# A change to a kernel

A Trainium2 kernel in raw Bass. Each change is traced through the code before it is run; then its result is given, and at the end why.

## The inputs

From the reference program:

~~~python
D_MODEL = 2048
BATCH = 1
SEQ = 512
DEPTH = 1
CHUNK = 64
W_A = D_MODEL // 2
W_B = D_MODEL // 2
D_MIX = W_A + W_B
H_A = 8
D_K = W_A // H_A
D_V = W_A // H_A
CONV_WIDTH = 31
N_IN = 4 * W_A + 3 * W_B
EPS = 1e-6
LB_FLOOR = 1e-30
kernel_name = "hgrn2_conformer_hybrid_trunk"
_drawn_inputs = setup_inputs
def setup_inputs(seed: int = 0) -> dict:
    key = jax.random.key(seed)
    ks = jax.random.split(key, 12)
    f32 = jnp.float32
    x = jax.random.normal(ks[0], (BATCH, SEQ, D_MODEL), f32)
    pre_norm_g = 1.0 + 0.05 * jax.random.normal(ks[1], (DEPTH, D_MODEL), f32)
    post_norm_g = 1.0 + 0.05 * jax.random.normal(ks[2], (DEPTH, D_MODEL), f32)
    w_in = jax.random.normal(ks[3], (DEPTH, D_MODEL, N_IN), f32) * D_MODEL ** -0.5
    lb_logits = 0.5 * jax.random.normal(ks[4], (DEPTH, W_A), f32)
    hg_norm_g = 1.0 + 0.05 * jax.random.normal(ks[5], (DEPTH, D_V), f32)
    dw_kernel = jax.random.normal(ks[6], (DEPTH, CONV_WIDTH, W_B), f32) * CONV_WIDTH ** -0.5
    dw_bias = 0.02 * jax.random.normal(ks[7], (DEPTH, W_B), f32)
    conv_ln_g = 1.0 + 0.05 * jax.random.normal(ks[8], (DEPTH, W_B), f32)
    conv_ln_b = 0.02 * jax.random.normal(ks[9], (DEPTH, W_B), f32)
    w_out = jax.random.normal(ks[10], (DEPTH, D_MIX, D_MODEL), f32) * D_MIX ** -0.5
    return {"x": x, "pre_norm_g": pre_norm_g, "post_norm_g": post_norm_g, "w_in": w_in,
            "lb_logits": lb_logits, "hg_norm_g": hg_norm_g, "dw_kernel": dw_kernel,
            "dw_bias": dw_bias, "conv_ln_g": conv_ln_g, "conv_ln_b": conv_ln_b, "w_out": w_out}
def setup_inputs(seed=0):
    import zlib
    import numpy as np
    out = dict(_drawn_inputs(seed))
    spreads = {}
    factors = {'dw_bias': 3.836, 'conv_ln_g': 2.777, 'conv_ln_b': 7.651}
    for name, (base, spread) in spreads.items():
        noise = np.random.default_rng([zlib.crc32(name.encode()), seed]).standard_normal(out[name].shape)
        drawn = base * np.exp(spread * noise) if base else spread * noise
        out[name] = __import__('jax').numpy.asarray(drawn.astype(out[name].dtype))
    for name, factor in factors.items():
        out[name] = (out[name] * factor).astype(out[name].dtype)
    return out
~~~

## The kernel

This version passes the check below. Parts that the changes do not touch are left out, as marked.

~~~python
from contextlib import ExitStack
import concourse.bass as bass
from concourse import mybir
def build_layer(nc, x, pre_norm_g, post_norm_g, w_in, lb_logits, hg_norm_g, dw_kernel, dw_bias,
                conv_ln_g, conv_ln_b, w_out, out):
    fp32, fp32r, i8 = mybir.dt.float32, mybir.dt.float32r, mybir.dt.int8
    ALU, ACT, AX = mybir.AluOpType, mybir.ActivationFunctionType, mybir.AxisListType
    ds = bass.ds
    P = 128
    _, T, D = x.shape
    W_A = lb_logits.shape[1]
    W_B = dw_bias.shape[1]
    TAPS = dw_kernel.shape[1]
    H = W_A // P
    J = W_B // P
    KT = D // P
    HK = KT // 2
    TT = T // P
    UW = HK * P
    RING = 4
    EPS, LB_FLOOR = 1e-6, 1e-30
    Q_SCALE = float(P) ** -0.5
    LN2_50 = 34.657359027997264
    WARM = 24
    AHEAD = 2
    CONV_T, HEAD_T = 3, 4
    CONV_U, HEAD_U = 2 * CONV_T, 2 * HEAD_T
    N_HEAD = J * CONV_U
    N_OUT = N_HEAD + H * HEAD_U
    CHUNKS = D // 512
    OUT_U = (W_A + W_B) // (2 * P)
    N_END = N_OUT + CHUNKS * OUT_U
    COL_Q, COL_F, COL_V, COL_GA = 0, W_A, 2 * W_A, 3 * W_A
    COL_U, COL_UG, COL_GB = 4 * W_A, 4 * W_A + W_B, 4 * W_A + 2 * W_B
    CONV_COLS = (COL_UG, COL_U)
    HEAD_COLS = (COL_F, COL_Q, COL_GB, COL_GA)
    VW = 2 * P
    VK = UW // VW
    LEVELS = {0: 64, 1: 32, 4: 4}
    MID_K, MID_Q = 2, 3
    WHOLE = 2
    RUN, GROUP = 8, 32
    GROUPS = P // GROUP
    MID_W = [GROUP - RUN * (i + 1) for i in range(3)]
    MID_AT = [GROUPS * sum(MID_W[:i]) for i in range(4)]
    MID = MID_AT[3]
    NEAR = 3 * P // 2
    NEAR_COPIES = 4
    MID_COPIES = 6
    COPIES = NEAR_COPIES + WHOLE + MID_COPIES + 1
    FOUR_MASK, TWO_MASK, NEAR_MASK = MID, MID + P // 2, MID + P
    HALF = T // 2
    PAIRS = [0, 1, 2] + [H // 2 + q for q in range(J // 2)] + [3]
    MIX_AT = [2 * q + r for q in PAIRS for r in range(2)]
    ctx = ExitStack()
    with ctx:
        def sb(name, shape, dt=fp32):
            return ctx.enter_context(nc.sbuf_tensor(name, shape, dt))
        def sems(names):
            return [ctx.enter_context(nc.semaphore(n)) for n in names.split()]
        h_hi = sb("h_hi", [P, KT * T], fp32r)
        h_lo = sb("h_lo", [P, KT * T], fp32r)
        w_raw = sb("w_raw", [P, RING * UW])
        w_hi = sb("w_hi", [P, RING * UW], fp32r)
        w_lo = sb("w_lo", [P, RING * UW], fp32r)
        mix = sb("mix", [P, KT * T])
        gates = sb("gates", [P, J * T])
        work = sb("work", [P, 20 * T + HALF])
        def part(n, k=1):
            return work[:, n * T:(n + k) * T]
        t1, t2, t3, t4 = (part(n) for n in range(4))
# ... lines 72 to 75 left out
        SQ_U = 6
# ... lines 77 to 79 left out
        PADW = TAPS - 1 + T
# ... lines 81 to 83 left out
        gcol = work[:, T:T + KT]
        stage = work[:, 4 * T:4 * T + 3 * P]
        ident = sb("ident", [P, P])
# ... lines 87 to 91 left out
        NPAR = TAPS + 4
        par = sb("par", [P, NPAR * J + 1])
        par3 = par[:, 0:NPAR * J].rearrange("p (n j) -> p n j", j=J)
        HGC = NPAR * J
# ... lines 96 to 100 left out
        ebl = sb("ebl", [P, TT])
        ssq = sb("ssq", [P, TT * CHUNKS])
        rst = sb("rst", [P, 2 * TT])
        epsb = sb("epsb", [P, 1])
        EPSB = epsb[:, 0:1]
        near_mask = mask[:, NEAR_MASK:]
        banks = ctx.enter_context(nc.psum_tensor("banks", [P, 8 * 512], fp32))
        def bank(n, k=1):
            return banks[:, n * 512:(n + k) * 512]
        def x_banks(tt):
            return bank(0, 4) if tt == 1 else bank(4, 4)
        def x_half(tt, half):
            return mix[:, tt * D + half * UW:tt * D + (half + 1) * UW].rearrange("p (k t) -> p k t", t=P)
        def h_half(h, tt, half):
            return h[:, :].rearrange("p (k t) -> p k t", t=T)[:, half * HK:(half + 1) * HK, tt * P:(tt + 1) * P]
        LV0, LV1, XB, OB = bank(4), bank(5), bank(6), bank(7)
        (x_in0, x_in1, x_in2, x_in3, gain_in, par_in, res_in, stored) = sems(
            "x_in0 x_in1 x_in2 x_in3 gain_in par_in res_in stored")
        x_in = [x_in0, x_in1, x_in2, x_in3]
        raw_in = sems("raw_in0 raw_in1 raw_in2 raw_in3")
        (hi_done, lo_done, unit_done) = sems("hi_done lo_done unit_done")
        (pool_c, ident_ready, masks_ready, par_t, par_ready, lb_v, lb_s) = sems(
            "pool_c ident_ready masks_ready par_t par_ready lb_v lb_s")
        (gain_t, gain_col, eps_ready, x_ss, x_rst, x_scaled, x_tr, x_norm, x_hi, x_lo) = sems(
            "gain_t gain_col eps_ready x_ss x_rst x_scaled x_tr x_norm x_hi x_lo")
        (ug_s, ug_taken, glu_ready, u_taken, gb_taken, tap_ready, tap_done, ysum_done) = sems(
            "ug_s ug_taken glu_ready u_taken gb_taken tap_ready tap_done ysum_done")
        (mean_done, cen_done, csq_done, vacc_done, var_done, lnr_s) = sems(
            "mean_done cen_done csq_done vacc_done var_done lnr_s")
        (ln_x, ln_v, ln_s, ln_sig) = sems("ln_x ln_v ln_s ln_sig")
        (gate_taken, gate_s, gate_ls, gate_sig, gate_ready) = sems(
            "gate_taken gate_s gate_ls gate_sig gate_ready")
        (hc_ready, f_s, f_v, f_la, key_ready, q_taken, v_taken) = sems(
            "hc_ready f_s f_v f_la key_ready q_taken v_taken")
# ... lines 135 to 143 left out
        def cut(t, m, odd):
            return t.rearrange("p (g two m) -> p g two m", two=2, m=m)[:, :, odd, :]
        def mid(t, i, blocks=TT):
            t = t.rearrange("p (c x) -> p c x", c=blocks)[:, :, MID_AT[i]:MID_AT[i + 1]]
            return t.rearrange("p c (g w) -> p c g w", g=GROUPS)
        def after(t, i, blocks=TT):
            return t.rearrange("p (c g x) -> p c g x", c=blocks, g=GROUPS)[:, :, :, RUN * (i + 1):]
        def runs(t, m):
            return t.rearrange("p (g m) -> p g m", m=m)
        def every_block(m, blocks=TT):
            return m.rearrange("p (one t) -> p one t", one=1).broadcast_to([P, blocks, m.shape[1]])
        def out_parts(tt):
            w = 512 if tt == TT - 1 else D
            return [(a, a + w) for a in range(0, D, w)]
        def run_pairs(m):
            return [(2 * m * r, m * r) for r in range(P // (2 * m))]
        def held(eng, value):
            return value if isinstance(value, int) else eng.to_reg(value)
        @block.sync
        def _(sp):
            def load_unit(n, slot, src, width):
                sp.dma_start(w_raw[:, slot * UW:(slot + 1) * UW].rearrange("p (k c) -> p k c", c=width),
                             src.rearrange("(k p) c -> p k c", p=P)).then_inc(raw_in[slot], 16)
            def in_unit(n, slot, half, col):
                load_unit(n, slot, w_in[0, half * UW:(half + 1) * UW, ds(col, P)], P)
            def conv_loads(i, first=False):
                for r in range(2):
                    for s in range(CONV_U):
                        m = CONV_U * r + s
                        n = 2 * CONV_U * i + m
                        if first and m == 2:
                            x_load(2)
                            x_load(3)
                        if first and m == RING:
                            par_loads()
                        if not (first and m < RING):
                            cut_before = held(sp, n - RING + 1)
                            sp.wait_ge(raw_in[m % RING], 16)
                            sp.wait_ge(lo_done, cut_before)
                        if s < 4:
                            in_unit(n, m % RING, s % 2, CONV_COLS[s // 2] + (2 * i + r) * P)
                        else:
                            k = VK * (2 * r + s - 4)
                            load_unit(n, m % RING, w_in[0, k * P:(k + VK) * P, ds(COL_V + i * VW, VW)], VW)
            def x_load(tt):
                sp.dma_start(mix[:, tt * D:(tt + 1) * D], x[0, tt * P:(tt + 1) * P, :]).then_inc(x_in[tt], 16)
            def par_loads():
                dwr = dw_kernel[0].rearrange("w (j c) -> (w j) c", c=P)
                R1 = TAPS * J - P
                sp.dma_start(stage[:, 0:P], dwr[0:P, :]).then_inc(par_in, 16)
                sp.dma_start(stage[0:R1, P:2 * P], dwr[P:TAPS * J, :]).then_inc(par_in, 16)
                sp.dma_start(stage[R1:R1 + J, P:2 * P], dw_bias[0].rearrange("(j c) -> j c", c=P)).then_inc(par_in, 16)
                for n, v in enumerate((conv_ln_g, conv_ln_b, lb_logits)):
                    sp.dma_start(stage[n * J:(n + 1) * J, 2 * P:3 * P], v[0].rearrange("(j c) -> j c", c=P)).then_inc(par_in, 16)
                sp.dma_start(stage[3 * J:3 * J + 1, 2 * P:3 * P], hg_norm_g).then_inc(par_in, 16)
            x_load(0)
            x_load(1)
# ... lines 201 to 203 left out
            with sp.Fori(0, H) as h:
                for u in range(HEAD_U):
                    n = N_HEAD + HEAD_U * h + u
                    cut_before = held(sp, n - RING + 1)
                    sp.wait_ge(raw_in[u % RING], 16)
                    sp.wait_ge(lo_done, cut_before)
                    in_unit(n, u % RING, u % 2, HEAD_COLS[u // 2] + h * P)
            with sp.Fori(0, CHUNKS) as c:
                for s in range(OUT_U):
                    n = N_OUT + OUT_U * c + s
                    cut_before = held(sp, n - RING + 1)
                    sp.wait_ge(raw_in[s % RING], 16)
                    sp.wait_ge(lo_done, cut_before)
                    load_unit(n, s % RING, w_out[0, 2 * P * PAIRS[s]:2 * P * (PAIRS[s] + 1), ds(c * 512, 512)], 512)
            parts = 0
            for tt in range(TT):
                for a, b in out_parts(tt):
                    parts += 1
                    sp.wait_ge(y_out, parts)
                    sp.dma_start(out[0, tt * P:(tt + 1) * P, a:b], mix[:, tt * D + a:tt * D + b]).then_inc(stored, 16)
            sp.wait_ge(stored, 16 * parts)
        @block.gpsimd
        def _(pool):
            g = nc.gpsimd
            count = [0]
            def link(ins):
                count[0] += 1
                ins.then_inc(pool_c, 1)
                pool.wait_ge(pool_c, count[0])
            link(g.memset(ones[:], 1.0))
            link(g.memset(ident[:], 1.0))
            g.affine_select(out=ident[:], in_=ident[:], pattern=[[-1, P]], compare_op=ALU.is_equal,
                            fill=0.0, base=0, channel_multiplier=1).then_inc(ident_ready, 1)
            link(g.memset(mask[:], 1))
            def lo_unit(n, s):
                pool.wait_ge(hi_done, n + 1)
                a = slice(s * UW, (s + 1) * UW)
                g.tensor_tensor(w_lo[:, a], w_raw[:, a], w_hi[:, a].bitcast(fp32), ALU.subtract).then_inc(lo_done, 1)
            def mask_step(n, second):
                if n < 3:
                    w = mask[:, MID_AT[n]:MID_AT[n + 1]].rearrange("p (g w) -> p g w", g=GROUPS)
                    first, then = [[-GROUP, GROUPS], [0, MID_W[n]]], [[GROUP, GROUPS], [0, MID_W[n]]]
                    low, base = -RUN * n, RUN * (n + 1) - 1
                elif n < 5:
                    m, at = ((4, FOUR_MASK), (2, TWO_MASK))[n - 3]
                    w = mask[:, at:at + P // 2].rearrange("p (g m) -> p g m", m=m)
                    first, then = [[-2 * m, P // (2 * m)], [0, m]], [[2 * m, P // (2 * m)], [0, m]]
                    low, base = 0, m - 1
                else:
                    w = near_mask.rearrange("p (g m) -> p g m", m=2)
                    first, then = [[-2, P // 2], [0, 2]], [[2, P // 2], [1, 2]]
                    low, base = 0, 0
                if not second:
                    return g.affine_select(out=w, in_=w, pattern=first, compare_op=ALU.is_ge, fill=0.0, base=low,
                                           channel_multiplier=1)
                return g.affine_select(out=w, in_=w, pattern=then, compare_op=ALU.is_ge, fill=0.0, base=base,
                                       channel_multiplier=-1)
            PEEL = 3
            for n in range(PEEL * RING):
                lo_unit(n, n % RING)
                if 4 <= n < 10:
                    link(mask_step(n - 4, False))
                    link(mask_step(n - 4, True))
            g.memset(probs, 0.0).then_inc(masks_ready, 1)
            with pool.Fori(PEEL, N_END // RING) as i:
                for s in range(RING):
                    lo_unit(RING * i + s, s)
        @block.scalar
        def _(act):
            A = nc.scalar.activation
            def hi_unit(n, slot, q, first=False, squares=None):
                act.wait_ge(raw_in[slot], 16 * (q + 1))
                if squares is not None:
                    act.wait_ge(norm_done, squares)
                if not first:
                    act.wait_ge(unit_done, n - RING + 1)
                a = slice(slot * UW, (slot + 1) * UW)
                A(w_hi[:, a], w_raw[:, a], ACT.Copy).then_inc(hi_done, 1)
            def softplus_of_abs(src, tmp, sem, base):
                A(tmp, src, ACT.Abs).then_inc(sem, 1)
                act.wait_ge(sem, base + 1)
                A(tmp, tmp, ACT.Exp, scale=-1.0).then_inc(sem, 1)
                act.wait_ge(sem, base + 2)
                A(tmp, tmp, ACT.Ln, bias=1.0).then_inc(sem, 1)
            nc.scalar.preload_act_table_set("natural_log_exp_and_others")
            act.dma_start(grow, pre_norm_g[0].rearrange("(k c) -> k c", c=P)).then_inc(gain_in, 16)
            def x_stats(tt):
                act.wait_ge(x_in[tt], 16)
                A(gates[:, 0:D], mix[:, tt * D:(tt + 1) * D], ACT.Square, accum_out=ssq[:, tt:tt + 1]).then_inc(x_ss, 1)
                act.wait_ge(x_ss, 2 * tt + 1)
                A(rst[:, tt:tt + 1], ssq[:, tt:tt + 1], ACT.Ln, scale=1.0 / D, bias=EPSB).then_inc(x_ss, 1)
                act.wait_ge(x_ss, 2 * tt + 2)
                A(rst[:, tt:tt + 1], rst[:, tt:tt + 1], ACT.Exp, scale=-0.5).then_inc(x_rst, 1)
            def x_hi_part(tt, half):
                act.wait_ge(x_norm, 2 * tt + half + 1)
                A(h_half(h_hi, tt, half), x_half(tt, half), ACT.Copy).then_inc(x_hi, 1)
            act.wait_ge(eps_ready, 1)
            x_stats(0)
            x_stats(1)
            hi_unit(0, 0, 0, first=True)
            x_hi_part(0, 0)
            hi_unit(1, 1, 0, first=True)
            x_hi_part(0, 1)
            x_hi_part(1, 0)
            x_hi_part(1, 1)
            x_stats(2)
            hi_unit(2, 2, 0, first=True)
            x_stats(3)
            hi_unit(3, 3, 0, first=True)
            for tt in (2, 3):
                x_hi_part(tt, 0)
                x_hi_part(tt, 1)
            act.wait_ge(lb_v, 1)
            A(lbw[:, 0:H], lbw[:, 0:H], ACT.Exp).then_inc(lb_s, 1)
            act.wait_ge(lb_v, 5)
            A(lbp[:, 0:H], lbw[:, H:2 * H], ACT.Ln, scale=-1.0, bias=1.0).then_inc(lb_s, 1)
            A(lbw[:, 3 * H:4 * H], lbw[:, 2 * H:3 * H], ACT.Ln).then_inc(lb_s, 1)
            def take_v(i):
                act.wait_ge(unit_done, 2 * CONV_U * (i + 1))
                A(mix[:, ds(2 * i * T, 2 * T)].rearrange("p (a c k) -> p c a k", a=2, k=P),
                  bank(4, TT).rearrange("p (c n) -> p c n", n=512)[:, :, 0:VW].rearrange("p c (a k) -> p c a k", k=P), ACT.Copy).then_inc(v_taken, 1)
            def conv_channel(i, r, first):
                j = 2 * i + r
# ... lines 327 to 345 left out
            def ln_square(j):
                act.wait_ge(cen_done, J)
                if j >= 2:
                    act.wait_ge(vacc_done, j - 1)
                A((t1, t2)[j % 2], mix[:, (H + j) * T:(H + j + 1) * T], ACT.Square).then_inc(csq_done, 1)
            def ln_rstd():
                act.wait_ge(var_done, 1)
                A(lnr, bank(3), ACT.Ln, scale=1.0 / W_B, bias=EPSB).then_inc(lnr_s, 1)
                act.wait_ge(lnr_s, 1)
                A(lnr, lnr, ACT.Exp, scale=-0.5).then_inc(lnr_s, 1)
            def ln_tile(j, s):
                if s == 0:
                    act.wait_ge(gb_taken, j + 1)
                    act.wait_ge(ln_v, 7 * j + 2)
                    A(t3, t1, ACT.Abs).then_inc(ln_s, 1)
                    A(t4, gates[:, ds(j * T, T)], ACT.Abs).then_inc(ln_s, 1)
                    act.wait_ge(ln_s, 4 * j + 2)
                    A(part(2, 2), part(2, 2), ACT.Exp, scale=-1.0).then_inc(ln_s, 1)
                    act.wait_ge(ln_s, 4 * j + 3)
                    A(part(2, 2), part(2, 2), ACT.Ln, bias=1.0).then_inc(ln_s, 1)
                if s == 1:
                    act.wait_ge(ln_v, 7 * j + 5)
                    A(t3, t3, ACT.Exp).then_inc(ln_sig, 1)
            def own(h, u, first):
                base = N_HEAD + HEAD_U * h
                if u == 2:
                    act.wait_ge(unit_done, base + 2)
                    if not first:
                        act.wait_ge(head_done, h - 1) if not isinstance(h, int) or h > 1 else None
                    softplus_of_abs(bank(0), t1, f_s, 3 * h)
                if u == 3:
                    act.wait_ge(f_v, 8 * h + 2)
                    if not first:
                        act.wait_ge(kdec_ready, h)
                        act.wait_ge(qdec_ready, h)
                    A(key, t3, ACT.Exp, scale=-1.0, bias=hcur[:, 0:1]).then_inc(key_ready, 1)
                    A(t1, t2, ACT.Abs, bias=hcur[:, 2:3]).then_inc(f_la, 1)
                    act.wait_ge(f_la, 3 * h + 1)
                    A(t1, t1, ACT.Exp, scale=-1.0).then_inc(f_la, 1)
# ... lines 385 to 448 left out
            def head_step(h, u, q0, squares=None):
                base = N_HEAD + HEAD_U * h
                hi_unit(base + u + AHEAD, (u + AHEAD) % RING, q0 + (u + AHEAD) // RING,
                        squares=squares if u == SQ_U + 1 else None)
# ... lines 453 to 460 left out
            def head_rest(h, first):
                for u in range(HEAD_U):
                    head_step(h, u, N_HEAD // RING + 2 * h, squares=h)
                    if first and u == 0:
                        ln_rstd()
                    late(h - 1, u, first)
                    own(h, u, False)
                    if u in (4, 5):
                        ln_tile(h - 1, u - 4)
# ... lines 470 to 472 left out
            def mix_hi(at):
                m = MIX_AT[at]
                act.wait_ge(unit_done, N_OUT - 1 if at < HK else N_OUT)
                if m < H:
                    act.wait_ge(head_done, m + 1)
                else:
                    act.wait_ge(ln_v, 7 * (m - H + 1))
                A(h_hi[:, at * T:(at + 1) * T], mix[:, m * T:(m + 1) * T], ACT.Copy).then_inc(mhi_done, 1)
            def take_sq(c, tt):
                if c < CHUNKS - 1:
                    act.wait_ge(y_taken, TT * c + tt + 1)
                else:
                    act.wait_ge(y_mm, (TT - 1) * c + tt + 1)
                if c:
                    act.wait_ge(y_sq, TT * (c - 1) + tt + 1)
                A(part(tt), bank(4 * (c % 2) + tt), ACT.Square, accum_out=ssq[:, tt * CHUNKS + c:tt * CHUNKS + c + 1]).then_inc(y_sq, 1)
            def out_hi(c, s):
                n = N_OUT + OUT_U * c + s + AHEAD
                if n < N_END:
                    hi_unit(n, n % RING, n // RING)
            for at in range(6):
                mix_hi(at)
            for s in range(OUT_U):
# ... lines 496 to 504 left out
                if s == 5:
                    act.dma_start(gates[:, 0:D], post_norm_g[0].partition_broadcast(P)).then_inc(gain_in, 16)
            for c in range(1, CHUNKS):
                for s in range(OUT_U):
                    out_hi(c, s)
                    if c == 1 and s == 0:
                        act.wait_ge(mlo_done, KT)
                        for tt in range(TT):
                            act.dma_start(work[:, 4 * T + tt * D:4 * T + (tt + 1) * D], x[0, tt * P:(tt + 1) * P, :]).then_inc(res_in, 16)
                    if s in (1, 2):
                        take_sq(c - 1, 2 * s - 2)
                        take_sq(c - 1, 2 * s - 1)
            for tt in range(TT):
                take_sq(CHUNKS - 1, tt)
                act.wait_ge(y_ssum, tt + 1)
                A(rst[:, tt:tt + 1], rst[:, TT + tt:TT + tt + 1], ACT.Ln, scale=1.0 / D, bias=EPSB).then_inc(y_rs, 1)
                act.wait_ge(y_rs, 2 * tt + 1)
                A(rst[:, tt:tt + 1], rst[:, tt:tt + 1], ACT.Exp, scale=-0.5).then_inc(y_rs, 1)
        @block.vector
        def _(dve):
            V = nc.vector
            V.memset(epsb[:], EPS).then_inc(eps_ready, 1)
            V.memset(apad[0][:, 0:TAPS - 1], 0.0)
            V.memset(apad[1][:, 0:TAPS - 1], 0.0)
            def x_scale(tt):
                dve.wait_ge(x_rst, tt + 1)
                for half in range(2):
                    a = mix[:, tt * D + half * UW:tt * D + (half + 1) * UW]
                    V.tensor_scalar(a, a, rst[:, tt:tt + 1], None, ALU.mult).then_inc(x_scaled, 1)
            def x_gain(tt, half):
                dve.wait_ge(x_tr, 2 * tt + half + 1)
                g = gcol[:, half * HK:(half + 1) * HK].rearrange("p (k one) -> p k one", one=1)
                V.tensor_tensor(x_half(tt, half),
                                x_banks(tt)[:, half * UW:(half + 1) * UW].rearrange("p (k t) -> p k t", t=P),
                                g.broadcast_to([P, HK, P]), ALU.mult).then_inc(x_norm, 1)
            def x_lo_part(tt, half):
                dve.wait_ge(x_hi, 2 * tt + half + 1)
                V.tensor_tensor(h_half(h_lo, tt, half), x_half(tt, half), h_half(h_hi, tt, half).bitcast(fp32),
                                ALU.subtract).then_inc(x_lo, 1)
            dve.wait_ge(ident_ready, 1)
            V.tensor_copy(ones_r[:, :], ones[:, :])
            dve.wait_ge(gain_t, 1)
            V.tensor_copy(gcol, bank(0)[:, 0:KT]).then_inc(gain_col, 1)
            dve.wait_ge(gain_col, 1)
            x_scale(0)
            x_gain(0, 0)
            x_scale(1)
            x_gain(0, 1)
            x_gain(1, 0)
            x_gain(1, 1)
            for half in range(2):
                x_lo_part(0, half)
                x_lo_part(1, half)
            x_scale(2)
            x_scale(3)
            for tt in (2, 3):
                x_gain(tt, 0)
                x_gain(tt, 1)
                x_lo_part(tt, 0)
                x_lo_part(tt, 1)
            dve.wait_ge(par_t, 1)
            V.tensor_copy(par[:, :], bank(2)[:, 0:NPAR * J + 1]).then_inc(par_ready, 1)
            dve.wait_ge(par_ready, 1)
            lgt = par3[:, TAPS + 3, :]
            V.tensor_tensor(lbw[:, 0:H], lgt, lgt, ALU.subtract).then_inc(lb_v, 1)
            dve.wait_ge(lb_s, 1)
            V.reciprocal(lbw[:, H:2 * H], lbw[:, 0:H]).then_inc(lb_v, 1)
            dve.wait_ge(lb_v, 2)
            V.tensor_tensor(lbw[:, 0:H], lbw[:, 0:H], lbw[:, H:2 * H], ALU.mult).then_inc(lb_v, 1)
            dve.wait_ge(lb_v, 3)
            V.tensor_tensor(lbw[:, H:2 * H], lbw[:, 0:H], lbw[:, 0:H], ALU.subtract).then_inc(lb_v, 1)
            dve.wait_ge(lb_v, 4)
            V.tensor_scalar(lbw[:, 2 * H:3 * H], lbw[:, H:2 * H], LB_FLOOR, 2.0 ** 50, ALU.max, ALU.mult).then_inc(lb_v, 1)
            dve.wait_ge(lb_s, 3)
            V.tensor_scalar(lbp[:, H:2 * H], lbw[:, 3 * H:4 * H], LN2_50, None, ALU.subtract).then_inc(lb_v, 1)
            dve.wait_ge(lb_v, 6)
            V.tensor_tensor(lbp[:, 2 * H:3 * H], lbp[:, 0:H], lbp[:, H:2 * H], ALU.subtract).then_inc(lb_v, 1)
            def conv_taps(j, r, a, b):
                acc = bank(2 + r)
                tp = tap[:, r * (TAPS + 1):(r + 1) * (TAPS + 1)]
                for w in range(a, b):
                    src = apad[r][:, w:w + T]
                    if w == 0:
                        V.tensor_scalar(acc, src, tp[:, 0:1], tp[:, TAPS:TAPS + 1], ALU.mult, ALU.add).then_inc(tap_done, 1)
                    else:
                        dve.wait_ge(tap_done, TAPS * j + w)
                        dst = acc if w < TAPS - 1 else mix[:, ds((H + j) * T, T)]
                        V.scalar_tensor_tensor(dst, src, tp[:, w:w + 1], acc, ALU.mult, ALU.add).then_inc(tap_done, 1)
            def add_to_sum(j, first):
                dve.wait_ge(tap_done, TAPS * (j + 1))
                y = mix[:, ds((H + j) * T, T)]
                if first:
                    V.tensor_copy(lnr, y).then_inc(ysum_done, 1)
                else:
                    dve.wait_ge(ysum_done, j)
                    V.tensor_tensor(lnr, lnr, y, ALU.add).then_inc(ysum_done, 1)
            def finish_conv(j, r, s, first):
                a, b = ((11, 17), (17, 23), (23, 27), (27, TAPS))[s]
                conv_taps(j, r, a, b)
                if s == 3:
                    add_to_sum(j, first)
            def conv_channel(j, r, first, second):
                for s in range(CONV_U):
                    if s == 2:
                        dve.wait_ge(ug_s, 3 * (j + 1))
                        V.scalar_tensor_tensor(glu, bank(0), 0.0, glu, ALU.min, ALU.subtract).then_inc(ug_taken, 1)
                    if s < 4 and not first:
                        finish_conv(j - 1, 1 - r, s, second)
                    if s == 4:
                        dve.wait_ge(glu_ready, j + 1)
                        dve.wait_ge(unit_done, CONV_U * j + 4)
                        V.tensor_tensor(apad[r][:, TAPS - 1:], bank(1), glu, ALU.mult).then_inc(u_taken, 1)
                        V.tensor_copy(tap[:, r * (TAPS + 1):(r + 1) * (TAPS + 1)], par3[:, 0:TAPS + 1, j]).then_inc(tap_ready, 1)
                        dve.wait_ge(u_taken, j + 1)
# ... lines 619 to 627 left out
            def centre():
                dve.wait_ge(mean_done, 1)
                for j in range(J):
                    y = mix[:, (H + j) * T:(H + j + 1) * T]
                    V.scalar_tensor_tensor(y, bank(2), -1.0 / W_B, y, ALU.mult, ALU.add).then_inc(cen_done, 1)
            def add_squares(j0, j1):
                for j in range(j0, j1):
                    dve.wait_ge(csq_done, j + 1)
                    sq = (t1, t2)[j % 2]
                    if j:
                        dve.wait_ge(vacc_done, j)
                        V.tensor_tensor(t3, t3, sq, ALU.add).then_inc(vacc_done, 1)
                    else:
                        V.tensor_copy(t3, sq).then_inc(vacc_done, 1)
# ... lines 642 to 728 left out
            def level_times(h, a, b, odd, what):
                for n in range(a, b):
                    dve.wait_ge(lev_e, 8 * h + n + 1)
                    if n in LEVELS:
                        m = LEVELS[n]
                        V.tensor_tensor(cut(lev[n], m, odd), cut(lev[n], m, odd), cut(what, m, odd), ALU.mult)
                    elif n == MID_K and not odd:
                        V.tensor_tensor(lev[n], lev[n], what, ALU.mult)
                    elif n == MID_Q and odd:
                        for i in range(3):
                            V.tensor_tensor(mid(lev[n], i), mid(lev[n], i), after(what, i), ALU.mult)
# ... lines 740 to 778 left out
            def late(g, u, first, last=False):
# ... lines 780 to 805 left out
                if u == SQ_U and not last:
                    dve.wait_ge(osq_hi, g + 1)
                    V.tensor_tensor(sq_lo, t4, sq_hi.bitcast(fp32), ALU.subtract).then_inc(osq_done, 1)
                if u == 7:
                    dve.wait_ge(rs_s, 2 * (g + 1))
                    V.tensor_tensor(t1, OB, t1, ALU.mult).then_inc(on_done, 1)
                    dve.wait_ge(on_done, g + 1)
                    dve.wait_ge(gate_ready, g + 1)
                    V.scalar_tensor_tensor(mix[:, ds(g * T, T)], t1, par[:, HGC:HGC + 1], sgate, ALU.mult, ALU.mult).then_inc(head_done, 1)
            for u in range(HEAD_U):
                if u < 4:
# ... lines 817 to 823 left out
            def head_rest(h, first):
                for u in range(HEAD_U):
                    late(h - 1, u, first)
                    if u in (4, 5, 6):
                        ln_tile(h - 1, u - 4, first)
                    own(h, u, False)
# ... lines 830 to 832 left out
            def mix_lo(at):
                m = MIX_AT[at]
                dve.wait_ge(mhi_done, at + 1)
                a = slice(at * T, (at + 1) * T)
                V.tensor_tensor(h_lo[:, a], mix[:, m * T:(m + 1) * T], h_hi[:, a].bitcast(fp32), ALU.subtract).then_inc(mlo_done, 1)
            def take_y(c, tt):
                if c == CHUNKS - 1:
                    dve.wait_ge(y_sq, TT * c + tt + 1)
                elif tt < TT - 1:
                    dve.wait_ge(y_mm, (TT - 1) * c + tt + 1)
                else:
                    dve.wait_ge(unit_done, N_OUT + OUT_U * (c + 1))
                V.tensor_tensor(mix[:, tt * D + c * 512:tt * D + (c + 1) * 512], bank(4 * (c % 2) + tt),
                                gates[:, c * 512:(c + 1) * 512], ALU.mult).then_inc(y_taken, 1)
            for at in range(6):
                mix_lo(at)
            for s in range(OUT_U):
# ... lines 850 to 852 left out
                for at in {1: (6, 7, 8, 9), 2: (10, 11), 3: (12,), 5: (13, 14), 7: (15,)}.get(s, ()):
                    mix_lo(at)
            dve.wait_ge(gain_in, 32)
            for c in range(CHUNKS - 1):
                for tt in range(TT):
                    take_y(c, tt)
            dve.wait_ge(res_in, 16 * TT)
            for tt in range(TT):
                dve.wait_ge(y_sq, TT * (CHUNKS - 1) + tt + 1)
                V.tensor_reduce(rst[:, TT + tt:TT + tt + 1], ssq[:, tt * CHUNKS:(tt + 1) * CHUNKS], AX.X, ALU.add).then_inc(y_ssum, 1)
                take_y(CHUNKS - 1, tt)
                dve.wait_ge(y_rs, 2 * (tt + 1))
                dve.wait_ge(y_taken, TT * (CHUNKS - 1) + tt + 1)
                for a, b in out_parts(tt):
                    y = mix[:, tt * D + a:tt * D + b]
                    V.scalar_tensor_tensor(y, y, rst[:, tt:tt + 1], work[:, 4 * T + tt * D + a:4 * T + tt * D + b],
                                           ALU.mult, ALU.add).then_inc(y_out, 1)
        @block.tensor
        def _(pe):
            mm = nc.tensor.matmul
            pe.wait_ge(ident_ready, 1)
            for _ in range(WARM):
                nc.tensor.transpose(OB[:, 0:P], ident[:, :], ident[:, :])
            pe.wait_ge(gain_in, 16)
            nc.tensor.transpose(bank(0)[:, 0:KT], grow, ident[0:KT, 0:KT]).then_inc(gain_t, 1)
            def x_transposes(tt, read):
                if read:
                    pe.wait_ge(x_norm, read)
                for k in range(KT):
                    if k % HK == 0:
                        pe.wait_ge(x_scaled, 2 * tt + k // HK + 1)
                    ins = nc.tensor.transpose(x_banks(tt)[:, k * P:(k + 1) * P],
                                              mix[:, tt * D + k * P:tt * D + (k + 1) * P], ident[:, :])
                    if k % HK == HK - 1:
                        ins.then_inc(x_tr, 1)
            def project_half(n, th):
                b, half = n // 2, n % 2
                v = slice(th * T // 2, (th + 1) * T // 2)
                pe.wait_ge(x_hi, 4 * th + half + 3)
                pe.wait_ge(lo_done, n + 1)
                for lo in range(2):
                    if lo:
                        pe.wait_ge(x_lo, 2 * half + 2 if th == 0 else 2 * TT)
                    for k in range(HK):
                        kt = half * HK + k
                        wh = w_hi[:, n * UW + k * P:n * UW + (k + 1) * P]
                        wl = w_lo[:, n * UW + k * P:n * UW + (k + 1) * P]
                        hh, hl = h_hi[:, kt * T:(kt + 1) * T][:, v], h_lo[:, kt * T:(kt + 1) * T][:, v]
                        if lo:
                            ins = mm(bank(b)[:, v], wh, hl, start=False, stop=kt == KT - 1)
                        else:
                            mm(bank(b)[:, v], wh, hh, start=kt == 0, stop=False)
                            mm(bank(b)[:, v], wl, hh, start=False, stop=False)
                if th:
                    ins.then_inc(unit_done, 1)
            x_transposes(0, 0)
            pe.wait_ge(gain_col, 1)
            x_transposes(1, 0)
            pe.wait_ge(x_norm, 4)
            project_half(0, 0)
            project_half(1, 0)
            x_transposes(2, 2)
            project_half(2, 0)
            x_transposes(3, 6)
            pe.wait_ge(par_in, 16 * 7)
            last = 3 * J + 1
            nc.tensor.transpose(bank(2)[:, 0:P], stage[:, 0:P], ident[:, :])
            nc.tensor.transpose(bank(2)[:, P:2 * P], stage[:, P:2 * P], ident[:, :])
            nc.tensor.transpose(bank(2)[:, 2 * P:2 * P + last], stage[0:last, 2 * P:3 * P], ident[0:last, 0:last]).then_inc(par_t, 1)
            project_half(3, 0)
            for n in range(RING):
                project_half(n, 1)
            def project(n, slot, half, b):
                pe.wait_ge(lo_done, n + 1)
                for k in range(HK):
                    kt = half * HK + k
                    wh = w_hi[:, slot * UW + k * P:slot * UW + (k + 1) * P]
                    wl = w_lo[:, slot * UW + k * P:slot * UW + (k + 1) * P]
                    hh, hl = h_hi[:, kt * T:(kt + 1) * T], h_lo[:, kt * T:(kt + 1) * T]
                    mm(bank(b), wh, hh, start=kt == 0, stop=False)
                    mm(bank(b), wh, hl, start=False, stop=False)
                    ins = mm(bank(b), wl, hh, start=False, stop=kt == KT - 1)
                ins.then_inc(unit_done, 1)
            def project_values(n, slot, vu):
                pe.wait_ge(lo_done, n + 1)
                for tt in range(TT):
                    o = bank(4 + tt)[:, 0:VW]
                    for k in range(VK):
                        a = slice((VK * vu + k) * T + tt * P, (VK * vu + k) * T + (tt + 1) * P)
                        w = slice(slot * UW + k * VW, slot * UW + (k + 1) * VW)
                        mm(o, h_hi[:, a], w_hi[:, w], start=vu == 0 and k == 0, stop=False)
                        mm(o, h_hi[:, a], w_lo[:, w], start=False, stop=False)
                        ins = mm(o, h_lo[:, a], w_hi[:, w], start=False, stop=vu == 3 and k == VK - 1)
                ins.then_inc(unit_done, 1)
# ... lines 947 to 1053 left out
            def out_products(c, s, tt):
                for k in range(2):
                    a = slice((2 * s + k) * T + tt * P, (2 * s + k) * T + (tt + 1) * P)
                    w = slice((s % RING) * UW + k * 512, (s % RING) * UW + (k + 1) * 512)
                    o = bank(4 * (c % 2) + tt)
                    mm(o, h_hi[:, a], w_hi[:, w], start=s == 0 and k == 0, stop=False)
                    mm(o, h_hi[:, a], w_lo[:, w], start=False, stop=False)
                    ins = mm(o, h_lo[:, a], w_hi[:, w], start=False, stop=s == OUT_U - 1 and k == 1)
                return ins
# ... lines 1063 to 1088 left out
_INS = ["x", "pre_norm_g", "post_norm_g", "w_in", "lb_logits", "hg_norm_g", "dw_kernel", "dw_bias",
        "conv_ln_g", "conv_ln_b", "w_out"]
def kernel(**inputs):
# ... lines 1092 to 1096 left out
    for name in _INS:
        a = np.ascontiguousarray(inputs[name])
        arrays[f"in_{name}"] = a
        args.append(nc.dram_tensor(f"in_{name}", a.shape, mybir.dt.from_np(a.dtype), kind="ExternalInput").ap())
    shape = inputs["x"].shape
    args.append(nc.dram_tensor("out_y", shape, mybir.dt.float32, kind="ExternalOutput").ap())
# ... lines 1103 to 1106 left out
~~~

## The check

Each version is built for the chip and then run in the instruction-level simulator with its race detector on. The run must end, and the outputs must be finite and agree with the reference within bounds. A version can fail by a data race, a semaphore race, a deadlock, NaN or inf, wrong values, a read of memory that it has not written, or a refusal by the build. The simulator fills memory that was never written with NaN and refuses most reads of bytes that still belong to an earlier tile.

## Change 1, to the kernel above

~~~diff
--- before.py
+++ after.py
@@ -107,22 +107,20 @@
         banks = ctx.enter_context(nc.psum_tensor("banks", [P, 8 * 512], fp32))
         def bank(n, k=1):
             return banks[:, n * 512:(n + k) * 512]
-        def x_banks(tt):
-            return bank(0, 4) if tt == 1 else bank(4, 4)
-        def x_half(tt, half):
-            return mix[:, tt * D + half * UW:tt * D + (half + 1) * UW].rearrange("p (k t) -> p k t", t=P)
-        def h_half(h, tt, half):
-            return h[:, :].rearrange("p (k t) -> p k t", t=T)[:, half * HK:(half + 1) * HK, tt * P:(tt + 1) * P]
+        def x_pair(th, k):
+            n = k // 2 if th == 0 else 2 + (k // 2) % 6
+            return bank(n)[:, (k % 2) * 2 * P:(k % 2 + 1) * 2 * P]
+        def h_pair(h, th, k):
+            return h[:, k * T + th * 2 * P:k * T + (th + 1) * 2 * P]
         LV0, LV1, XB, OB = bank(4), bank(5), bank(6), bank(7)
-        (x_in0, x_in1, x_in2, x_in3, gain_in, par_in, res_in, stored) = sems(
-            "x_in0 x_in1 x_in2 x_in3 gain_in par_in res_in stored")
-        x_in = [x_in0, x_in1, x_in2, x_in3]
+        (gain_in, par_in, res_in, stored) = sems("gain_in par_in res_in stored")
+        x_in = sems("x_in0a x_in0b x_in1a x_in1b x_in2 x_in3")
         raw_in = sems("raw_in0 raw_in1 raw_in2 raw_in3")
         (hi_done, lo_done, unit_done) = sems("hi_done lo_done unit_done")
         (pool_c, ident_ready, masks_ready, par_t, par_ready, lb_v, lb_s) = sems(
             "pool_c ident_ready masks_ready par_t par_ready lb_v lb_s")
-        (gain_t, gain_col, eps_ready, x_ss, x_rst, x_scaled, x_tr, x_norm, x_hi, x_lo) = sems(
-            "gain_t gain_col eps_ready x_ss x_rst x_scaled x_tr x_norm x_hi x_lo")
+        (gain_t, gain_col, eps_ready, x_ss, x_rst, x_scaled, x_tr, x_hi, x_lo, x_sq, x_ln) = sems(
+            "gain_t gain_col eps_ready x_ss x_rst x_scaled x_tr x_hi x_lo x_sq x_ln")
         (ug_s, ug_taken, glu_ready, u_taken, gb_taken, tap_ready, tap_done, ysum_done) = sems(
             "ug_s ug_taken glu_ready u_taken gb_taken tap_ready tap_done ysum_done")
         (mean_done, cen_done, csq_done, vacc_done, var_done, lnr_s) = sems(
@@ -157,6 +155,8 @@
             return [(a, a + w) for a in range(0, D, w)]
         def run_pairs(m):
             return [(2 * m * r, m * r) for r in range(P // (2 * m))]
+        def x_tr_count(th, k):
+            return k // 4 + 1 if th == 0 else KT // 4 + k // 4 + 1
         def held(eng, value):
             return value if isinstance(value, int) else eng.to_reg(value)
         @block.sync
@@ -173,6 +173,7 @@
                         n = 2 * CONV_U * i + m
                         if first and m == 2:
                             x_load(2)
+                        if first and m == 3:
                             x_load(3)
                         if first and m == RING:
                             par_loads()
@@ -186,7 +187,12 @@
                             k = VK * (2 * r + s - 4)
                             load_unit(n, m % RING, w_in[0, k * P:(k + VK) * P, ds(COL_V + i * VW, VW)], VW)
             def x_load(tt):
-                sp.dma_start(mix[:, tt * D:(tt + 1) * D], x[0, tt * P:(tt + 1) * P, :]).then_inc(x_in[tt], 16)
+                if tt < 2:
+                    for half in range(2):
+                        a, b = half * UW, (half + 1) * UW
+                        sp.dma_start(mix[:, tt * D + a:tt * D + b], x[0, tt * P:(tt + 1) * P, a:b]).then_inc(x_in[2 * tt + half], 16)
+                else:
+                    sp.dma_start(mix[:, tt * D:(tt + 1) * D], x[0, tt * P:(tt + 1) * P, :]).then_inc(x_in[2 + tt], 16)
             def par_loads():
                 dwr = dw_kernel[0].rearrange("w (j c) -> (w j) c", c=P)
                 R1 = TAPS * J - P
@@ -287,32 +293,41 @@
                 A(tmp, tmp, ACT.Ln, bias=1.0).then_inc(sem, 1)
             nc.scalar.preload_act_table_set("natural_log_exp_and_others")
             act.dma_start(grow, pre_norm_g[0].rearrange("(k c) -> k c", c=P)).then_inc(gain_in, 16)
-            def x_stats(tt):
-                act.wait_ge(x_in[tt], 16)
-                A(gates[:, 0:D], mix[:, tt * D:(tt + 1) * D], ACT.Square, accum_out=ssq[:, tt:tt + 1]).then_inc(x_ss, 1)
-                act.wait_ge(x_ss, 2 * tt + 1)
-                A(rst[:, tt:tt + 1], ssq[:, tt:tt + 1], ACT.Ln, scale=1.0 / D, bias=EPSB).then_inc(x_ss, 1)
-                act.wait_ge(x_ss, 2 * tt + 2)
+            def x_root(tt):
+                act.wait_ge(x_ss, tt + 1)
+                A(rst[:, tt:tt + 1], ssq[:, tt:tt + 1], ACT.Ln, scale=1.0 / D, bias=EPSB).then_inc(x_ln, 1)
+                act.wait_ge(x_ln, tt + 1)
                 A(rst[:, tt:tt + 1], rst[:, tt:tt + 1], ACT.Exp, scale=-0.5).then_inc(x_rst, 1)
-            def x_hi_part(tt, half):
-                act.wait_ge(x_norm, 2 * tt + half + 1)
-                A(h_half(h_hi, tt, half), x_half(tt, half), ACT.Copy).then_inc(x_hi, 1)
+            def x_stats_halves(tt):
+                for half in range(2):
+                    act.wait_ge(x_in[2 * tt + half], 16)
+                    A(gates[:, half * UW:(half + 1) * UW], mix[:, tt * D + half * UW:tt * D + (half + 1) * UW], ACT.Square,
+                      accum_out=ssq[:, 4 + 2 * tt + half:5 + 2 * tt + half]).then_inc(x_sq, 1)
+                act.wait_ge(x_sq, 2 * tt + 2)
+                A(ssq[:, tt:tt + 1], ssq[:, 4 + 2 * tt:5 + 2 * tt], ACT.Identity,
+                  bias=ssq[:, 5 + 2 * tt:6 + 2 * tt]).then_inc(x_ss, 1)
+                x_root(tt)
+            def x_hi_part(th, k):
+                act.wait_ge(x_tr, x_tr_count(th, k))
+                A(h_pair(h_hi, th, k), x_pair(th, k), ACT.Copy, scale=gcol[:, k:k + 1]).then_inc(x_hi, 1)
             act.wait_ge(eps_ready, 1)
-            x_stats(0)
-            x_stats(1)
+            x_stats_halves(0)
+            x_stats_halves(1)
             hi_unit(0, 0, 0, first=True)
-            x_hi_part(0, 0)
+            act.wait_ge(gain_col, 1)
+            for k in range(HK):
+                x_hi_part(0, k)
             hi_unit(1, 1, 0, first=True)
-            x_hi_part(0, 1)
-            x_hi_part(1, 0)
-            x_hi_part(1, 1)
-            x_stats(2)
+            for k in range(HK, KT):
+                x_hi_part(0, k)
             hi_unit(2, 2, 0, first=True)
-            x_stats(3)
+            x_root(2)
+            act.wait_ge(x_in[5], 16)
+            A(gates[:, D:2 * D], mix[:, 3 * D:4 * D], ACT.Square, accum_out=ssq[:, 3:4]).then_inc(x_ss, 1)
+            x_root(3)
             hi_unit(3, 3, 0, first=True)
-            for tt in (2, 3):
-                x_hi_part(tt, 0)
-                x_hi_part(tt, 1)
+            for k in range(KT):
+                x_hi_part(1, k)
             act.wait_ge(lb_v, 1)
             A(lbw[:, 0:H], lbw[:, 0:H], ACT.Exp).then_inc(lb_s, 1)
             act.wait_ge(lb_v, 5)
@@ -531,37 +546,26 @@
                 for half in range(2):
                     a = mix[:, tt * D + half * UW:tt * D + (half + 1) * UW]
                     V.tensor_scalar(a, a, rst[:, tt:tt + 1], None, ALU.mult).then_inc(x_scaled, 1)
-            def x_gain(tt, half):
-                dve.wait_ge(x_tr, 2 * tt + half + 1)
-                g = gcol[:, half * HK:(half + 1) * HK].rearrange("p (k one) -> p k one", one=1)
-                V.tensor_tensor(x_half(tt, half),
-                                x_banks(tt)[:, half * UW:(half + 1) * UW].rearrange("p (k t) -> p k t", t=P),
-                                g.broadcast_to([P, HK, P]), ALU.mult).then_inc(x_norm, 1)
-            def x_lo_part(tt, half):
-                dve.wait_ge(x_hi, 2 * tt + half + 1)
-                V.tensor_tensor(h_half(h_lo, tt, half), x_half(tt, half), h_half(h_hi, tt, half).bitcast(fp32),
-                                ALU.subtract).then_inc(x_lo, 1)
+            def x_lo_part(th, k):
+                dve.wait_ge(x_hi, KT * th + 2 * (k // 2) + 2)
+                V.scalar_tensor_tensor(h_pair(h_lo, th, k), x_pair(th, k), gcol[:, k:k + 1], h_pair(h_hi, th, k).bitcast(fp32),
+                                       ALU.mult, ALU.subtract).then_inc(x_lo, 1)
             dve.wait_ge(ident_ready, 1)
             V.tensor_copy(ones_r[:, :], ones[:, :])
             dve.wait_ge(gain_t, 1)
             V.tensor_copy(gcol, bank(0)[:, 0:KT]).then_inc(gain_col, 1)
             dve.wait_ge(gain_col, 1)
             x_scale(0)
-            x_gain(0, 0)
             x_scale(1)
-            x_gain(0, 1)
-            x_gain(1, 0)
-            x_gain(1, 1)
-            for half in range(2):
-                x_lo_part(0, half)
-                x_lo_part(1, half)
+            for k in range(KT):
+                x_lo_part(0, k)
+            dve.wait_ge(x_in[4], 16)
+            V.tensor_tensor_reduce(gates[:, 0:D], mix[:, 2 * D:3 * D], mix[:, 2 * D:3 * D], scale=1.0, scalar=0.0,
+                                   op0=ALU.mult, op1=ALU.add, accum_out=ssq[:, 2:3]).then_inc(x_ss, 1)
             x_scale(2)
             x_scale(3)
-            for tt in (2, 3):
-                x_gain(tt, 0)
-                x_gain(tt, 1)
-                x_lo_part(tt, 0)
-                x_lo_part(tt, 1)
+            for k in range(KT):
+                x_lo_part(1, k)
             dve.wait_ge(par_t, 1)
             V.tensor_copy(par[:, :], bank(2)[:, 0:NPAR * J + 1]).then_inc(par_ready, 1)
             dve.wait_ge(par_ready, 1)
@@ -871,56 +875,64 @@
         def _(pe):
             mm = nc.tensor.matmul
             pe.wait_ge(ident_ready, 1)
-            for _ in range(WARM):
-                nc.tensor.transpose(OB[:, 0:P], ident[:, :], ident[:, :])
+            def keep_warm(n):
+                for _ in range(n):
+                    mm(OB[:, 3 * P:], ident[:, :], ident[:, :], start=True, stop=True)
+            keep_warm(WARM)
             pe.wait_ge(gain_in, 16)
             nc.tensor.transpose(bank(0)[:, 0:KT], grow, ident[0:KT, 0:KT]).then_inc(gain_t, 1)
-            def x_transposes(tt, read):
-                if read:
-                    pe.wait_ge(x_norm, read)
-                for k in range(KT):
+            def x_transposes(th, tt, k0, k1, mark):
+                for k in range(k0, k1):
                     if k % HK == 0:
                         pe.wait_ge(x_scaled, 2 * tt + k // HK + 1)
-                    ins = nc.tensor.transpose(x_banks(tt)[:, k * P:(k + 1) * P],
+                    ins = nc.tensor.transpose(x_pair(th, k)[:, (tt % 2) * P:(tt % 2 + 1) * P],
                                               mix[:, tt * D + k * P:tt * D + (k + 1) * P], ident[:, :])
-                    if k % HK == HK - 1:
+                    if mark and k % 4 == 3:
                         ins.then_inc(x_tr, 1)
             def project_half(n, th):
                 b, half = n // 2, n % 2
                 v = slice(th * T // 2, (th + 1) * T // 2)
-                pe.wait_ge(x_hi, 4 * th + half + 3)
-                pe.wait_ge(lo_done, n + 1)
-                for lo in range(2):
-                    if lo:
-                        pe.wait_ge(x_lo, 2 * half + 2 if th == 0 else 2 * TT)
+                pe.wait_ge(hi_done, n + 1)
+                for part in range(3):
+                    if part == 2:
+                        pe.wait_ge(lo_done, n + 1)
                     for k in range(HK):
                         kt = half * HK + k
-                        wh = w_hi[:, n * UW + k * P:n * UW + (k + 1) * P]
-                        wl = w_lo[:, n * UW + k * P:n * UW + (k + 1) * P]
-                        hh, hl = h_hi[:, kt * T:(kt + 1) * T][:, v], h_lo[:, kt * T:(kt + 1) * T][:, v]
-                        if lo:
-                            ins = mm(bank(b)[:, v], wh, hl, start=False, stop=kt == KT - 1)
-                        else:
-                            mm(bank(b)[:, v], wh, hh, start=kt == 0, stop=False)
-                            mm(bank(b)[:, v], wl, hh, start=False, stop=False)
+                        w = (w_lo if part == 2 else w_hi)[:, n * UW + k * P:n * UW + (k + 1) * P]
+                        h = (h_lo if part == 1 else h_hi)[:, kt * T:(kt + 1) * T][:, v]
+                        if n < 2:
+                            if part == 0:
+                                pe.wait_ge(x_hi, KT * th + kt + 1)
+                            if part == 1:
+                                pe.wait_ge(x_lo, KT * th + kt + 1)
+                        if (n, th, part, k) == (0, 0, 0, 0):
+                            pe.wait_ge(x_lo, 2)
+                        if (n, th, part, k) == (2, 0, 0, 0):
+                            pe.wait_ge(x_lo, 4)
+                        ins = mm(bank(b)[:, v], w, h, start=part == 0 and kt == 0, stop=part == 2 and kt == KT - 1)
                 if th:
                     ins.then_inc(unit_done, 1)
-            x_transposes(0, 0)
             pe.wait_ge(gain_col, 1)
-            x_transposes(1, 0)
-            pe.wait_ge(x_norm, 4)
-            project_half(0, 0)
-            project_half(1, 0)
-            x_transposes(2, 2)
-            project_half(2, 0)
-            x_transposes(3, 6)
+            x_transposes(0, 0, 0, KT, False)
+            keep_warm(WARM // 4)
+            x_transposes(0, 1, 0, KT, True)
+            for n in range(RING):
+                project_half(n, 0)
+            pe.wait_ge(x_lo, KT)
+            for k0 in range(0, 12, 4):
+                x_transposes(1, 2, k0, k0 + 4, False)
+                x_transposes(1, 3, k0, k0 + 4, True)
+            pe.wait_ge(x_lo, KT + 4)
+            x_transposes(1, 2, 12, KT, False)
+            x_transposes(1, 3, 12, KT, True)
+            project_half(0, 1)
             pe.wait_ge(par_in, 16 * 7)
+            pe.wait_ge(x_lo, 2 * KT)
             last = 3 * J + 1
             nc.tensor.transpose(bank(2)[:, 0:P], stage[:, 0:P], ident[:, :])
             nc.tensor.transpose(bank(2)[:, P:2 * P], stage[:, P:2 * P], ident[:, :])
             nc.tensor.transpose(bank(2)[:, 2 * P:2 * P + last], stage[0:last, 2 * P:3 * P], ident[0:last, 0:last]).then_inc(par_t, 1)
-            project_half(3, 0)
-            for n in range(RING):
+            for n in range(1, RING):
                 project_half(n, 1)
             def project(n, slot, half, b):
                 pe.wait_ge(lo_done, n + 1)
~~~

### Trace

1. The hunks in order:
- `x_banks`, `x_half`, `h_half` become `x_pair(th, k)` (256 columns of a PSUM bank) and `h_pair`. `x_in` grows to six semaphores, `x_norm` goes, and `x_sq`, `x_ln` come.
- `x_tr_count` is new.
- sync: `x_load(2)` and `x_load(3)` sit before units 2 and 3, and token tiles 0 and 1 load as halves.
- scalar: halved squares, an `Identity` add, `x_root`, and `x_hi_part` from PSUM with `scale=gcol`.
- vector: `x_gain` goes, `x_lo_part` reads PSUM, and `tensor_tensor_reduce` makes tile 2's sum.
- tensor: `keep_warm`, re-ordered transposes, and a three-part `project_half`.

2. Shapes: T=512, D=2048, KT=16, HK=8, UW=1024, TT=4, CHUNKS=4, J=8. `ssq` has 16 columns. The halves use `4 + 2*tt + half`, so columns 4..7, and the sums use 0..3. `gates` has J*T=4096 columns, so `gates[:, D:2*D]` ends exactly at its edge. Net semaphore growth is three.

3. x loads. `x_load(0)` raises `x_in[0]`, `x_in[1]`; `x_load(1)` raises 2 and 3; tiles 2 and 3 raise `x_in[2 + tt]`, that is 4 and 5. ACT waits on 0..3 and 5, and DVE waits on `x_in[4]`. Each is incremented once, to 16, so no in-flight DMAs share a semaphore. `x_scale(3)` on DVE has no direct wait on `x_in[5]`, but `dve.wait_ge(x_rst, tt + 1)` at 4 follows ACT's square, which waited for it.

4. Statistics counts. `x_sq` is 2 after tile 0 and 4 after tile 1, matching `2 * tt + 2`. Tile 1's first square rewrites `gates[:, 0:UW]` only after the wait for 2, so that earlier write has finished.

5. `x_ss` now has two incrementing engines: ACT gives 1 and 2, DVE gives 3, ACT gives 4. Can ACT's tile-3 increment satisfy `x_root(2)`'s wait for 3? It is issued after that wait on the same queue, so no. Can DVE's increment come before ACT's second? DVE passes `x_scale(1)` first, which needs `x_rst` 2, itself after `x_ss` 2. Each value has one meaning. `x_ln` goes 1..4 and orders Ln before the in-place Exp.

6. `gates` as scratch for two engines: DVE's reduce writes `gates[:, 0:D]`. ACT's last write there, tile 1's second half, precedes `x_rst` 2, which DVE has waited on. ACT's tile-3 square uses the other half. `x_scale(2)` rewrites `mix` tile 2 after `x_rst` 3, which depends on the reduce's own completion.

7. Operand forms. `x_lo_part` takes one PSUM tensor, a [P,1] SBUF scalar and one SBUF tensor. The Trainium skill's PSUM page allows VectorE at most one PSUM tensor input, and this has one. ACT reads PSUM with a pointer scale; the ScalarE page allows scale as a per-partition pointer. `Identity` is a cheap function; the ScalarE page says such fillers are in every set. `tensor_tensor_reduce` takes two SBUF inputs from the same partitions, so the start quadrants agree; the Trainium skill does not say what its builder signature is, which leaves a small risk.

8. Transposes, th=0. Bank k//2 runs 0..7. Bank 0 first holds the gain transpose; `pe.wait_ge(gain_col, 1)` precedes reuse. Tile 0 fills columns 0..127 of each pair unmarked, and tile 1 fills 128..255 with marks at k=3,7,11,15, so `x_tr` is 1..4. `x_tr_count(0,k)` gives 1 for k=0..3 and 4 for k=12..15. Matmul-type instructions complete in order on the tensor engine, so the mark covers tile 0 as well. ACT reading banks 0 and 1 meets PE only in banks 2 and up.

9. `keep_warm` writes bank 7, columns 384..511. After tile 0, columns 0..127 and 256..383 hold transposes of k=14, 15. Does `start=True` destroy them? It clears written bits, not data, and its columns are tile 1's half of k=15, overwritten afterwards. Nobody is reading bank 7 then. This closes.

10. ACT against DVE in one bank: ACT's k and k+1 share a bank. `dve.wait_ge(x_hi, KT * th + 2 * (k // 2) + 2)` gives 2 for k=0,1, 10 for k=8, 16 for k=15; in th=1, 18 to 32. DVE enters a bank only after both ACT reads.

11. `project_half` in th=0 writes banks 0 and 1. For (0,0,0,0) PE waits `x_hi` 1 and `x_lo` 2, so bank 0's pairs k=0,1 have both been read. For n=2 `x_lo` 4 frees bank 1. Unit 0 waits for `x_hi`, `x_lo` 1..8, and unit 1 for 9..16; units 2 and 3 inherit them. `hi_done` n+1 covers `w_hi`, and `lo_done` n+1 comes before part 2 reads `w_lo`. The three products are hi·hi, hi·lo, lo·hi as before. Only kt=0 of part 0 starts the bank, and the odd unit's last product stops it. th=1's start clears bits of finished columns only.

12. th=1. `x_lo` 16 says all eight banks have been read. k=0..11 go to banks 2..7, marks making `x_tr` 5, 6, 7. Tile 2 waits `x_scaled` 5 and 6 (k=0, 8), tile 3 waits 7 and 8. k=12..15 map to banks 2 and 3 again, after `x_lo` 20, which means k=0..3 have been read by both engines. The last mark makes 8 = `x_tr_count(1,12)`. The parameter transposes reuse bank 2 after `x_lo` 32.

13. A cycle? ACT's `x_root(2)` needs DVE's reduce, which needs `x_lo_part(0, 15)`, needing ACT's first sixteen parts, all earlier. PE's `project_half(3, 0)` needs `hi_unit(3)`, which needs `x_root(3)` and loads, none needing th=1. `x_lo` 20 needs only `x_tr` 5. PE's `par_in` wait is fed by `par_loads`, issued before sync's ring wait. Everything can advance.

14. `gcol` lives in `work[:, T:T + KT]`, the bytes of `t2`, and is now read later. ACT proceeds past `lb_v` 1, which DVE raises after `par_t`, which follows `x_lo` 32; its own reads are earlier. DVE's later writes to `t2` come after its own wait for `par_t`, which follows `x_lo` 32, so its reads of `gcol` are complete by then. Aliases of `grow`, `glu`, `apad` are in left-out lines, but unit 1 is counted in `unit_done` only after `x_lo` 32.

15. Numerics: `h_hi` rounds x·g, and `h_lo` is the same product less `h_hi`; the residue absorbs any rounding difference. The old transposed copy in `mix` has no remaining printed reader.

16. No fault was found. The riskiest new access is PE overwriting banks 2 and 3 with k=12..15 while ACT and DVE work through th=1; `pe.wait_ge(x_lo, KT + 4)` closes it. The residual doubt lies in the builder's acceptance of `tensor_tensor_reduce`. The forecast is a pass.

Verdict before the run: it passes the check (chance of passing: 81 in 100).

### Result

The version passed the check.

## Why change 1 passed

A near version failed with a data race:

~~~text
PsumBankConflict: PSUM bank conflict (core 0): DVE READ(banks) and the earlier Activation READ(banks) both use PSUM bank 0, partitions 0-31, and nothing orders them: the earlier instruction is Activation instruction #14 and engine DVE is only synchronized with Activation instructions through #13.
Prior Instruction I-509 : ACT Activation wait:S[x_tr]>=1 out=[dt.float32r@h_hi_set+512:[[8192, 128], [1, 256]]] in=[dt.float32@banks_set+256:[[4096, 128], [1, 256]], 0, dt.float32@work_set+513:[[10496, 128], [1, 1]], 0] func=ActivationFunctionType.Copy  update:S[x_hi]++1
[cut]
~~~

From that version to this one:

~~~diff
--- before.py
+++ after.py
@@ -548,5 +548,5 @@
                     V.tensor_scalar(a, a, rst[:, tt:tt + 1], None, ALU.mult).then_inc(x_scaled, 1)
             def x_lo_part(th, k):
-                dve.wait_ge(x_hi, KT * th + k + 1)
+                dve.wait_ge(x_hi, KT * th + 2 * (k // 2) + 2)
                 V.scalar_tensor_tensor(h_pair(h_lo, th, k), x_pair(th, k), gcol[:, k:k + 1], h_pair(h_hi, th, k).bitcast(fp32),
                                        ALU.mult, ALU.subtract).then_inc(x_lo, 1)
~~~

The tightest place is the shared PSUM bank of `x_pair`: for th=0, k=0 and k=1 are two 256-column halves of bank 0. ACT reads a half in `x_hi_part` and DVE reads it again in `x_lo_part`, so DVE on k=0 can meet ACT on k=1 although the columns differ.

The near version waited for `KT * th + k + 1`. For k=0 that is `x_hi` 1, which covers only ACT's first part. The message names the other read: Activation I-509, writing `h_hi_set+512` (k=1) from `banks_set+256`, is instruction #14, while DVE is synchronized only through #13. The passing line `dve.wait_ge(x_hi, KT * th + 2 * (k // 2) + 2)` makes k=0 and k=1 both wait for 2, and k=14 and 15 wait for 16, so both ACT reads of a bank end before DVE enters it.

The deciding rule is in the message, and the Trainium skill's PSUM page agrees: two engines on one bank and quadrant collide, read against read included, even at disjoint columns.

Against PE, reuse is held by `x_lo` 2 and 4 for banks 0 and 1, 16 before th=1, and 20 before banks 2 and 3 come round again.

On a chip. No chip run of this version is shown, and a pass in the simulator leaves that open.

The trace in hindsight. The forecast was right. Step 10 decided it: it saw that k and k+1 share a bank and counted the wait as 2, 10, 16 and 18 to 32; those values recount correctly. Step 16 ranked PE's reuse of banks 2 and 3 as riskier, but the near version broke at step 10's place.

The result settles the open doubt of steps 7 and 16 for the build and simulator: `tensor_tensor_reduce` is accepted as written. Step 14 left the aliases of `grow`, `glu` and `apad` to lines left out; the pass shows no conflict there in this run.

To carry over. When a change makes two engines read PSUM tiles directly and packs two tiles into one bank, check that the second engine waits for the first engine's last access to the whole bank, not only to its own tile, reads included.
